# A change to a kernel

A Trainium2 kernel in raw Bass. Each change is traced through the code before it is run; then its result is given, and at the end why.

## The inputs

From the reference program:

~~~python
D_MODEL = 1024
BATCH = 1
SEQ = 512
DEPTH = 1
HEAD_DIM = 64
MOBA_HEADS = 8
MOBA_WIDTH = MOBA_HEADS * HEAD_DIM
MOBA_BLOCK = 256
MOBA_TOPK = 3
MOBA_Q_BLOCK = 64
ALIBI_MAX = 8.0
GLA_HEADS = 4
GLA_DK = 64
GLA_DV = 128
GLA_KEY_WIDTH = GLA_HEADS * GLA_DK
GLA_VAL_WIDTH = GLA_HEADS * GLA_DV
GLA_GATE_RANK = 16
GLA_GATE_TAU = 16.0
GLA_CHUNK = 64
MIX_WIDTH = MOBA_WIDTH + GLA_VAL_WIDTH
PROJ_WIDTH = 3 * MOBA_WIDTH + 2 * GLA_KEY_WIDTH + 2 * GLA_VAL_WIDTH + GLA_GATE_RANK
N_EXPERTS = 32
TOP_K = 4
D_EXPERT = D_MODEL
SWIGLU_ALPHA = 1.702
SWIGLU_LIMIT = 7.0
MOE_ROW_BLOCK = 128
PLE_DIM = 256
EPS = 1e-6
kernel_name = 'hybrid_moba_gla_moe_ple'
_drawn_inputs = setup_inputs
def setup_inputs(seed: int = 0) -> dict:
    key = jax.random.key(seed)
    ks = jax.random.split(key, 19)
    L = DEPTH
    def nrm(k, shape, scale):
        return jax.random.normal(k, shape, jnp.float32) * scale
    return {
        'x': nrm(ks[0], (BATCH, SEQ, D_MODEL), 1.0),
        'p': nrm(ks[1], (DEPTH, BATCH, SEQ, PLE_DIM), 1.0),
        'g_mix': 1.0 + nrm(ks[2], (L, D_MODEL), 0.01),
        'w_in': nrm(ks[3], (L, D_MODEL, PROJ_WIDTH), D_MODEL ** -0.5),
        'w_gla_gate': nrm(ks[4], (L, GLA_GATE_RANK, GLA_KEY_WIDTH), GLA_GATE_RANK ** -0.5),
        'b_gla_gate': nrm(ks[5], (L, GLA_KEY_WIDTH), 0.1),
        'g_gla_norm': 1.0 + nrm(ks[6], (L, GLA_DV), 0.01),
        'w_out': nrm(ks[7], (L, MIX_WIDTH, D_MODEL), MIX_WIDTH ** -0.5),
        'g_ffn': 1.0 + nrm(ks[8], (L, D_MODEL), 0.01),
        'w_router': nrm(ks[9], (L, D_MODEL, N_EXPERTS), D_MODEL ** -0.5),
        'b_router': nrm(ks[10], (L, N_EXPERTS), 0.01),
        'w1': nrm(ks[11], (L, N_EXPERTS, D_MODEL, 2 * D_EXPERT), D_MODEL ** -0.5),
        'b1': nrm(ks[12], (L, N_EXPERTS, 2 * D_EXPERT), 0.01),
        'w2': nrm(ks[13], (L, N_EXPERTS, D_EXPERT, D_MODEL), D_EXPERT ** -0.5),
        'b2': nrm(ks[14], (L, N_EXPERTS, D_MODEL), 0.01),
        'w_ple_gate': nrm(ks[15], (L, D_MODEL, D_MODEL), D_MODEL ** -0.5),
        'w_ple_proj': nrm(ks[16], (L, PLE_DIM, D_MODEL), PLE_DIM ** -0.5),
        'g_ple': 1.0 + nrm(ks[17], (L, D_MODEL), 0.01),
        'g_final': 1.0 + nrm(ks[18], (D_MODEL,), 0.01),
    }
def setup_inputs(seed=0):
    import zlib
    import numpy as np
    out = dict(_drawn_inputs(seed))
    spreads = {}
    factors = {'g_gla_norm': 12.562,
     'b1': 25.215,
     'b2': 96.544,
     'g_ple': 200.0,
     'g_final': 199.029,
     'g_mix': 2.981,
     'g_ffn': 11.529,
     'b_router': 13.264}
    for name, (base, spread) in spreads.items():
        noise = np.random.default_rng([zlib.crc32(name.encode()), seed]).standard_normal(out[name].shape)
        drawn = base * np.exp(spread * noise) if base else spread * noise
        out[name] = __import__('jax').numpy.asarray(drawn.astype(out[name].dtype))
    for name, factor in factors.items():
        out[name] = (out[name] * factor).astype(out[name].dtype)
    return out
~~~

## The kernel

This version passes the check below. Parts that the changes do not touch are left out, as marked.

~~~python
from contextlib import ExitStack
import concourse.bass as bass
from concourse import mybir
F32 = mybir.dt.float32
I32 = mybir.dt.int32
U32 = mybir.dt.uint32
U8 = mybir.dt.uint8
F32R = mybir.dt.float32r
ALU = mybir.AluOpType
ACT = mybir.ActivationFunctionType
AX = mybir.AxisListType
P = 128
SEQ = 512
D = 1024
NT = SEQ // P
NC = D // P
# ... lines 17 to 23 left out
TOPK = 4
CAP = 96
NEXTRA = SEQ * TOPK // CAP
NBLK = NE + NEXTRA
# ... lines 28 to 32 left out
MASKED = -1.0e30
NK = 12
# ... lines 35 to 40 stand in the diff
GPARTS = 4
def hybrid_layer(nc, x, p, g_mix, w_in, w_gla_gate, b_gla_gate, g_gla_norm, w_out, g_ffn, w_router, b_router,
                 w1, b1, w2, b2, w_ple_gate, w_ple_proj, g_ple, g_final, out):
    ctx = ExitStack()
    with ctx:
        def sb(name, shape, dt=F32):
            return ctx.enter_context(nc.sbuf_tensor(name, shape, dt))
        def sem(name):
            return ctx.enter_context(nc.semaphore(name))
        f_rows = nc.dram_tensor("f_rows", (SEQ + CAP, D), F32, kind="Internal").ap()
        y_sums = nc.dram_tensor("y_sums", (NZ * CAP, D), F32, kind="Internal").ap()
        def scope(*shapes):
            with ExitStack() as held_here:
# ... lines 54 to 59 stand in the diff
            n = 1
            for s in shape:
# ... lines 62 to 81 left out
        actT = sb("actT", [P, NC, SEQ])
        b1raw = actT[:].rearrange("p c n -> p (c n)")[:, 0:512]
        b2s = actT[:].rearrange("p c n -> p (c n)")[CAP:P, 3 * D:4 * D]
        YR = actT[:].rearrange("p c n -> p (c n)")[0:CAP, 3 * D:4 * D]
        ident = sb("ident", [P, P])
        before = sb("before", [P, P])
# ... lines 88 to 92 left out
        vc = sb("vc", [P, 19])
# ... lines 94 to 129 left out
        dist, chunk_ok, wag, wgate, wr, AT, OMS, M, wst = scope(
            ("dist", [P, 1280], F32),
            ("chunk_ok", [P, GH, P], U8),
            ("wag", [P, NC, RANK], F32), ("wgate", [RANK, 256], F32), ("wr", [P, NC, NE], F32),
            ("AT", [P, 512], F32), ("OMS", [P, 512], F32), ("M", [P, 6656], F32),
            ("wst", [P, 2, NC, 512], F32))
        AT, OMS = AT[:], OMS[:]
        wide = OMS.rearrange("p (t e) -> p t e", t=NT)
# ... lines 138 to 143 stand in the diff
        pleo = wst[:, 1, :, :].rearrange("p a b -> p (a b)").rearrange("p (t n) -> p t n", t=NT)
        Pm = M[:, 0:2048].rearrange("p (b n) -> p b n", b=4)
# ... lines 146 to 159 left out
        BB, _, HIDr, HIDTh, HIDTl, T1, T2, SIG, XG, XTh, XTl, W45, _, sel = scope(
            ("BB", [P, D], F32R), ("skip7", [P, 2048], F32),
            ("HIDr", [CAP, D], F32),
            ("HIDTh", [P, NC, CAP], F32R), ("HIDTl", [P, NC, CAP], F32R),
            ("T1", [CAP, 512], F32), ("T2", [CAP, 512], F32), ("SIG", [CAP, 512], F32),
            ("XG", [CAP, D], F32),
            ("XTh", [P, NC, CAP], F32R), ("XTl", [P, NC, CAP], F32R),
# ... lines 167 to 169 left out
        _, tables = scope(("skipR", [P, D], F32), ("tables", [P, NT * TOPK, NBLK + NEXTRA], F32))
# ... lines 171 to 175 left out
        TL, = scope(("TL", [P, 9728], F32))
        _, h2Th, h2Tl = scope(("skip8", [P, 4096], F32), ("h2Th", [P, 2, NC, P], F32R), ("h2Tl", [P, 2, NC, P], F32R))
# ... lines 178 to 180 left out
        actf = actT[:].rearrange("p c n -> p (c n)")
        gple = actf[:, 0:D]
        _, acc3 = scope(("skip9", [P, XT_AT], F32), ("acc3", [P, D], F32))
# ... lines 184 to 188 left out
        ps = ctx.enter_context(nc.psum_tensor("ps", [P, 8, 512], F32))
# ... lines 190 to 197 left out
        wst_in = [sem("wst_in0"), sem("wst_in1")]
# ... lines 199 to 213 left out
        p_hi = sem("p_hi")
        p_lo = sem("p_lo")
# ... lines 216 to 229 left out
        st_ready = sem("st_ready")
# ... lines 231 to 245 left out
        go_rs = sem("go_rs")
        on_ready = sem("on_ready")
# ... lines 248 to 253 stand in the diff
        h_ms = sem("h_ms")
        h_rs = sem("h_rs")
# ... lines 256 to 278 left out
        xg_in = sem("xg_in")
# ... lines 280 to 289 left out
        w_lo = sem("w_lo")
# ... lines 291 to 354 left out
        def load_chunk(sp, b, k, e, slot=None):
            if k in (4, 5, 10, 11):
                f = 512 + 256 * (k - 4) if k < 6 else 256 * (k - 10)
                src = w2[0, bass.ds(e, 1), f:f + 256, :]
            else:
                c, n = 256 * (k % 6), 1024 * (k // 6)
                src = w1[0, bass.ds(e, 1), c:c + 256, n:n + 1024]
            slot = k % WRING if slot is None else slot
            sp.dma_start(w_slot(slot).rearrange("p (c n) -> p c n", c=2),
                         src.rearrange("o (c p) n -> p (o c) n", p=P)).then_inc(w_in_s[slot], 16)
        def load_expert(sp, b, e, before_e):
            for k in range(NK):
                sp.wait_ge(w_lo, chunks(0, k + 6) if first_block(b - 1) and k < 4 else b * NK + (k - 7))
                load_chunk(sp, b, k, before_e if k in (4, 5) else e)
# ... lines 369 to 377 left out
        def _(sp):
            for t in range(NT):
                sp.dma_start(H[:, t], x[0, t * P:(t + 1) * P, :]).then_inc(x_in[t], 16)
            for i in range(6):
                if i >= 1:
                    sp.wait_ge(p_lo, 4 * i)
                sp.dma_start(wst[:, 0], w_in_v[:, :, CH[i][1]:CH[i][1] + 512]).then_inc(wst_in[0], 16)
# ... lines 385 to 388 left out
            for n in range(2):
                if n == 0:
                    sp.wait_ge(p_lo, 24)
                else:
                    sp.wait_ge(proj, NGRP)
                    for t in range(NT):
                        sp.dma_start(H[:, t], x[0, t * P:(t + 1) * P, :]).then_inc(x_back, 16)
# ... lines 396 to 416 stand in the diff
            for k in range(10, NK):
                load_chunk(sp, 0, k, 0)
# ... lines 419 to 429 left out
            for k in (4, 5):
                sp.wait_ge(w_lo, (n + NE) * NK + (k - 11))
                load_chunk(sp, n + NE, k, last_e, k - 4)
            for g in range(4):
                sp.wait_ge(w_lo, (n + NE) * NK + (g - 5))
# ... lines 435 to 440 left out
            sp.wait_ge(w_lo, (n + NE) * NK + (-1))
# ... lines 442 to 448 left out
        def _(pool):
# ... lines 450 to 491 left out
            for h in range(GH):
                lo = 64 * (1 - h % 2)
# ... lines 494 to 508 left out
            def gather(b):
                if b > 0:
                    pool.wait_ge(xt_done, b)
                pool.indirect_dma_start(XG[:], None, f_rows, bass.IndirectOffsetOnAxis(ap=row_of[:, b:b + 1].bitcast(U32), axis=0)).then_inc(xg_in, 16)
# ... lines 513 to 532 left out
            def scale_ple(i):
# ... lines 534 to 538 left out
                pool.tensor_tensor(pleo[:, t, n], pleo[:, t, n], gple[:, n], ALU.mult).then_inc(ple_scaled, 1)
# ... lines 540 to 551 left out
            pool.wait_ge(w_lo, (n + NE) * NK - 1)
# ... lines 553 to 559 left out
        def _(act):
# ... lines 561 to 568 left out
            act.activation(wagh[:], wag[:], ACT.Copy).then_inc(wag_hi, 1)
            act.wait_ge(turned_out, 1)
            for g in range(NC):
                act.wait_ge(proj, g + 1)
                act.activation(aTh[:, g], ps[:, g], ACT.Copy, scale=vc[:, g:g + 1]).then_inc(proj_out, 1)
            def upper(i):
                act.wait_ge(wst_in[0], 16 * (i + 1))
                for k in range(4):
# ... lines 577 to 582 left out
                    act.activation(PWh[:, 2 * k:2 * k + 2], wst[:, 0, 2 * k:2 * k + 2], ACT.Copy).then_inc(p_hi, 1)
                    if i == 0 and k == 2:
                        evac(GRP_AG, agT)
            def evac(g, dst, scale=1.0):
                act.wait_ge(proj, g + 1)
                act.activation(dst, ps[0:dst.shape[0], g % 4], ACT.Copy, scale=scale).then_inc(proj_out, 1)
            upper(0)
            for hp in range(2):
                act.wait_ge(proj, GRP_GATE + hp + 1)
                act.activation(G[:, hp], ps[:, (GRP_GATE + hp) % 4], ACT.Identity, bias=vc[:, 16 + hp:17 + hp]).then_inc(proj_out, 1)
# ... lines 593 to 620 left out
            for hp in range(2):
                act.wait_ge(proj, GRP["ktok"] + hp + 1)
                act.activation(ktok[:, :, hp * P:(hp + 1) * P], ps[:, (GRP["ktok"] + hp) % 4].rearrange("p (t f) -> p t f", t=NT),
                               ACT.Copy).then_inc(proj_out, 1)
            for t in range(NT):
# ... lines 626 to 631 stand in the diff
                if t >= 1:
                    act.wait_ge(rg_ready, t)
                else:
# ... lines 635 to 640 stand in the diff
                act.activation(Pm[:, u % 4, 0:n], Pm[:, u % 4, 0:n], ACT.Exp, bias=nmax[:, u:u + 1],
                               accum_out=rsum[:, u:u + 1]).then_inc(p_exp, 1)
            def pt_copy(u):
# ... lines 644 to 647 left out
                act.activation(PTs[:, u % 2, 0:n], ps[:, 6 + u % 2, 0:n], ACT.Copy).then_inc(pt_out, 1)
# ... lines 649 to 658 left out
            for t in range(NT):
                for j in range(MH // 2 + 1):
# ... lines 661 to 666 stand in the diff
                    if j == 1:
                        act.wait_ge(go_done, t + 1)
                        if t >= 1:
                            act.wait_ge(tg_done, t)
                        act.activation(ON, ps[:, 1], ACT.Square).then_inc(go_sq, 1)
# ... lines 672 to 681 stand in the diff
                if tail_k is not None:
                    act.wait_ge(w_in_s[k - 4], b * 32 + 16)
                    act.wait_ge(piece_used, b * NK + (k - 9))
                    act.activation(HL[:, k % HRING, 0], w_slot(k - 4), ACT.Copy).then_inc(w_hi, 1)
                    return
                act.wait_ge(w_in_s[k % WRING], landed(b, k))
# ... lines 688 to 697 stand in the diff
            act.wait_ge(e_in, 1)
            act.activation(ex4[:], ex4[:], ACT.Exp).then_inc(e_out, 1)
# ... lines 700 to 705 stand in the diff
            def ple_square(t):
                act.wait_ge(pp_done, t + 1)
                act.activation(pleo[:, t], ple_rows(t), ACT.Square, accum_out=ss[:, 7:8]).then_inc(pp_ss, 1)
            def ple_scale(t):
                act.wait_ge(pp_rs, t + 1)
                act.activation(pleo[:, t], ple_rows(t), ACT.Copy, scale=rstd[:, 5:6]).then_inc(pp_out, 1)
            def move_out(b, h):
                act.wait_ge(th_done, b * 2 + (h + 1))
                act.activation(HIDTh[:, 4 * h:4 * h + 4], ps[:, 2 * h, 0:4 * CAP].rearrange("p (f j) -> p f j", f=4),
                               ACT.Copy).then_inc(hth_out, 1)
# ... lines 716 to 718 left out
            def split_x(b):
# ... lines 720 to 722 left out
                act.activation(halves(XTh[:]), ps[:, 6:8, 0:4 * CAP], ACT.Copy).then_inc(xh_ready, 1)
            def choose_bias(b):
# ... lines 725 to 728 left out
                act.activation(sel[:], pair[:, bass.ds(b, 1)].to_broadcast([P, CAP]), ACT.Copy).then_inc(sel_ready, 1)
            def store_y(b, used, second=False):
                act.wait_ge(gcol_ready, b + 1)
                act.activation(gcol[:], slot_gate[:, bass.ds(b, 1)], ACT.Copy).then_inc(gcol_ready, 1)
# ... lines 733 to 736 left out
                for i in range(2):
                    act.activation(YR[:, i * 512:(i + 1) * 512], ps[0:CAP, 4 + i], ACT.Copy, scale=gcol[:]).then_inc(yr_out, 1)
            def expert_block(b, second=False):
                split_hi(b, 0)
                split_x(b)
                split_hi(b, 1)
# ... lines 743 to 773 left out
            act.activation(slot_gate[:], ps[0:CAP, 5, 0:NBLK + NEXTRA], ACT.Copy).then_inc(slot_gates_out, 1)
            act.wait_ge(gt_done, 1)
            act.activation(GT, ps[CAP:P, 4], ACT.Copy).then_inc(gt_out, 1)
# ... lines 777 to 790 left out
            def gate_hi(g):
                act.wait_ge(w_in_s[2 + g], (n + NE) * 32 + (16 if g < 2 else 0))
                act.wait_ge(piece_used, (n + NE) * NK + (g - 3))
                act.activation(HL[:, (2 + g) % HRING, 0], w_slot(2 + g), ACT.Copy).then_inc(w_hi, 1)
# ... lines 795 to 798 left out
            for i in range(2):
                act.activation(YR[:, i * 512:(i + 1) * 512], ps[0:CAP, 4 + i], ACT.Copy).then_inc(last_out, 1)
            gate_hi(3)
            def tail_norm(t):
                for i, (lo, hi) in enumerate(tail_parts(t)):
# ... lines 804 to 806 left out
                    act.activation(OUTB[:, t % 2, lo:hi], H[:, t, lo:hi], ACT.Square, accum_out=sst[:, t + i:t + i + 1]).then_inc(h3_ss, 1)
            def h2_turned(t):
                for i in range(2):
# ... lines 810 to 812 left out
                    act.activation(h2Th[:, t % 2, 4 * i:4 * i + 4], ps[:, 6 + i].rearrange("p (c q) -> p c q", c=4), ACT.Copy).then_inc(h2h_out, 1)
            h2_turned(0)
            for t in range(NT):
# ... lines 816 to 818 left out
                for i, (lo, hi) in enumerate(tail_parts(t)):
                    act.wait_ge(gm_done, 2 * t + hi // 512)
                    if t >= 2:
                        act.wait_ge(h3_ready, t - 1)
                    act.activation(SG[:, t % 2, lo:hi], ps[:, a:a + 2].rearrange("p a n -> p (a n)")[:, lo:hi], ACT.Sigmoid).then_inc(gm_sig, 1)
# ... lines 824 to 827 left out
        def _(pe):
# ... lines 829 to 855 left out
            for i, (name, _) in enumerate(CH):
                if name == "v":
# ... lines 858 to 865 left out
                    for c in range(7):
                        t, r = c // 2, GC * (c % 2)
                        bank, at = 4 + c % 2 + 2 * (t // 2), 256 * (t % 2)
                        for h in range(GH):
                            lo = 64 * (h % 2)
                            last = pe.matmul(ps[lo:lo + 64, bank, at + (h // 2) * P:at + (h // 2 + 1) * P],
# ... lines 872 to 874 left out
                for j in range(4):
                    g = GRP[name] + j
                    pe.wait_ge(proj_out, g - 3)
                    for c in range(NC):
                        if j == 0 and c % 2 == 0:
                            pe.wait_ge(p_lo, 4 * i + c // 2 + 1)
                        if name in ("qk_g", "q", "k"):
                            cols = slice(j * P, (j + 1) * P)
                            pairs = [(PWh[:, c, cols], aTh[:, c]), (PWh[:, c, cols], aTl[:, c]), (PWl[:, c, cols], aTh[:, c])]
                        else:
                            rows = slice(j * P, (j + 1) * P)
                            pairs = [(aTh[:, c, rows], PWh[:, c]), (aTh[:, c, rows], PWl[:, c]), (aTl[:, c, rows], PWh[:, c])]
                        for m, (l, r) in enumerate(pairs):
                            last = pe.matmul(ps[:, g % 4], l, r, start=(c == 0 and m == 0), stop=(c == NC - 1 and m == 2))
# ... lines 889 to 891 left out
            def mix_out(t, n, c):
                last_tile = t == NT - 1
# ... lines 894 to 914 stand in the diff
                    last = pe.transpose(ps[:, TURN_BANK[i], c * P:(c + 1) * P], H[:, t, (4 * i + c) * P:(4 * i + c + 1) * P], ident[:])
                last.then_inc(ft_done, 1)
            def router(t):
                pe.wait_ge(ft_out, 2 * t + 2)
                pe.wait_ge(wr_ready, 1)
                for c in range(NC):
                    last = pe.matmul(ps[:, 2, 0:NE], actT[:, c, t * P:(t + 1) * P], wr[:, c], start=(c == 0), stop=(c == NC - 1))
# ... lines 922 to 926 left out
            for t in range(NT):
                tt = slice(t * P, (t + 1) * P)
# ... lines 929 to 935 left out
                for j in range(MH // 2 + 2):
                    if j < MH // 2:
# ... lines 938 to 940 left out
                        else:
                            pe.wait_ge(st_ready, 14)
                        for i in range(2):
                            lo = 64 * i
                            pe.matmul(ps[:, 4 + i, 0:(t + 1) * P], qT[lo:lo + 64, j, tt], kT[lo:lo + 64, j, 0:(t + 1) * P],
                                      start=True, stop=True).then_inc(s_done, 1)
                    if j >= 2:
# ... lines 948 to 954 stand in the diff
                                last = pe.matmul(ps[64 * i:64 * i + 64, 0, p0 * P:(p0 + 1) * P], v_[:, k, h * 64:(h + 1) * 64],
                                                 PTs[:, h % 2, k * P:(k + 1) * P], start=(k == 0), stop=(k == t))
# ... lines 957 to 960 left out
                    if t >= 1:
                        for c in MIX_STEPS[j]:
                            mix_out(t - 1, c // NC, c % NC)
# ... lines 964 to 971 left out
                    if j == 1:
# ... lines 973 to 979 left out
                                             start=False, stop=True)
# ... lines 981 to 988 stand in the diff
                            last = pe.transpose(ps[:, 2, c * P:(c + 1) * P], ON[:, c * P:(c + 1) * P], ident[:])
# ... lines 990 to 1005 left out
            for c in range(NC):
# ... lines 1007 to 1060 left out
            def turn_x(b):
                pe.wait_ge(xg_in, b * 16 + 16)
# ... lines 1063 to 1065 left out
            def w1_chunk(b, k):
                h, s = k // 6, k % HRING
                pe.wait_ge(w_lo, chunks(b, k))
# ... lines 1069 to 1090 left out
            def w2_chunk(b, h, j, k, ready):
                s = k % HRING
                pe.wait_ge(w_lo, ready)
# ... lines 1094 to 1199 left out
        def _(dve):
# ... lines 1201 to 1208 left out
            dve.tensor_copy(vc[:], ps[:, 7, 0:19]).then_inc(turned_out, 1)
            def norm_x(t):
                dve.wait_ge(rstd_ready, t + 1)
                dve.tensor_scalar(xs[:, t], H[:, t], rstd[:, t:t + 1], None, ALU.mult).then_inc(xs_ready, 1)
# ... lines 1213 to 1218 left out
            dve.tensor_tensor(wagl[:], wag[:], wagh[:].bitcast(F32), ALU.subtract).then_inc(wag_lo, 1)
            norm_x(NT - 1)
            for g in range(NC):
                dve.wait_ge(proj_out, g + 1)
                dve.scalar_tensor_tensor(out=aTl[:, g], in0=ps[:, g], scalar=vc[:, g:g + 1], in1=aTh[:, g].bitcast(F32),
                                         op0=ALU.mult, op1=ALU.subtract).then_inc(at_lo, 1)
            def rest(i):
                for k in range(4):
                    c = slice(2 * k, 2 * k + 2)
                    dve.wait_ge(p_hi, 4 * i + k + 1)
                    dve.tensor_tensor(PWl[:, c], wst[:, 0, c], PWh[:, c].bitcast(F32), ALU.subtract).then_inc(p_lo, 1)
# ... lines 1230 to 1234 left out
            dve.tensor_tensor(wr[:], wr[:], vc[:, 8:16].unsqueeze(2).to_broadcast([P, NC, NE]), ALU.mult).then_inc(wr_ready, 1)
# ... lines 1236 to 1238 left out
            link(dve.tensor_tensor(G, G, tmpG, ALU.subtract))
            dve.wait_ge(consts, 4)
            for hp in range(2):
                dve.tensor_tensor_scan(G[:, hp], keep, G[:, hp], 0.0, ALU.mult, ALU.add).then_inc(g_ready, 1)
            dve.wait_ge(g_ready, 2)
            for hp in range(2):
                gv = G[:, hp].rearrange("p (c s) -> p c s", s=GC)
                dve.tensor_tensor(ktail[:, hp].rearrange("p (c s) -> p c s", s=GC), gv[:, :, GC - 1:GC].to_broadcast([P, 8, GC]), gv,
                                  ALU.subtract).then_inc(dg_ready, 1)
# ... lines 1248 to 1250 left out
            for h in range(GH):
                lo = 64 * (h % 2)
                dve.tensor_tensor(qz[lo:lo + 64, h], qraw[lo:lo + 64, h // 2], eG[lo:lo + 64, h // 2], ALU.mult).then_inc(gla_kq, 1)
            dve.wait_ge(eg_neg, 1)
            for hp in range(2):
                dve.tensor_tensor(kd[:, hp], kraw[:, hp], tmpG[:, hp], ALU.mult).then_inc(gla_kq, 1)
            rest(2)
            dve.wait_ge(dg_exp, 1)
            for hp in range(2):
                dve.tensor_tensor(ktail[:, hp], ktail[:, hp], kraw[:, hp], ALU.mult).then_inc(kt_ready, 1)
# ... lines 1261 to 1264 left out
            for c in range(7):
                bank, at = 4 + c % 2 + 2 * (c // 4), 256 * ((c // 2) % 2)
                if c >= 1:
                    dve.wait_ge(st_ready, 2 * c)
                for hp in range(2):
                    dve.scalar_tensor_tensor(out=st[:, c + 1, hp], in0=st[:, c, hp], scalar=eG[:, hp, c * GC + GC - 1:c * GC + GC],
                                             in1=ps[:, bank, at + hp * P:at + (hp + 1) * P], op0=ALU.mult, op1=ALU.add).then_inc(st_ready, 1)
            rest(5)
            for t in range(NT):
# ... lines 1274 to 1279 stand in the diff
                    dve.wait_ge(x_back, 16 * NT)
                dve.tensor_tensor(H[:, t, n * 512:(n + 1) * 512], H[:, t, n * 512:(n + 1) * 512], ps[:, bank], ALU.add).then_inc(h_ready, 1)
# ... lines 1282 to 1284 left out
            def ffn_rows(t):
# ... lines 1286 to 1288 left out
                dve.scalar_tensor_tensor(out=F, in0=H[:, t], scalar=rstd[:, 4:5], in1=gffn, op0=ALU.mult, op1=ALU.mult).then_inc(f_ready, 1)
            def half_turned(t, i, count):
                dve.wait_ge(ft_done, count)
                dve.tensor_copy(actT[:, 4 * i:4 * i + 4, t * P:(t + 1) * P], ps[:, TURN_BANK[i]].rearrange("p (c q) -> p c q", c=4)).then_inc(ft_out, 1)
            def logits(t):
                dve.wait_ge(lg_done, t + 1)
                dve.scalar_tensor_tensor(out=L[:, t], in0=ps[:, 2, 0:NE], scalar=rstd[:, 4:5], in1=b_all[:], op0=ALU.mult,
                                         op1=ALU.add).then_inc(lg_out, 1)
# ... lines 1297 to 1305 stand in the diff
                link(dve.reciprocal(rinv[:, u:u + 2], rsum[:, u:u + 2]))
                for i in (u, u + 1):
                    dve.tensor_scalar(Pm[:, i % 4, 0:n], Pm[:, i % 4, 0:n], rinv[:, i:i + 1], None, ALU.mult).then_inc(p_scaled, 1)
            dve.wait_ge(consts, 17)
            for t in range(NT):
# ... lines 1311 to 1315 left out
                for h in range(MH):
# ... lines 1317 to 1320 left out
                    dve.scalar_tensor_tensor(out=Pm[:, u % 4, 0:n], in0=dist[:, dbase[t]:dbase[t] + n], scalar=slope[h],
                                             in1=ps[:, 4 + h % 2, 0:n], op0=ALU.mult, op1=ALU.add).then_inc(s_masked, 1)
                    dve.wait_ge(s_masked, u + 1)
# ... lines 1324 to 1329 stand in the diff
                        add_mix(t - 1, 0)
                    if h == 4:
                        dve.wait_ge(go_sq, t + 1)
                        link(dve.tensor_reduce(ssg[:], ON.rearrange("p (h v) -> p h v", h=GH), AX.X, ALU.add))
                        dve.tensor_scalar(ssg[:], ssg[:], 1.0 / P, EPS, ALU.mult, ALU.add).then_inc(go_ss, 1)
                    if h == 5:
                        dve.wait_ge(go_rs, t + 1)
                        link(dve.tensor_tensor(ON.rearrange("p (h v) -> p h v", h=GH), ps[:, 1].rearrange("p (h v) -> p h v", h=GH),
                                               rsg[:].unsqueeze(2).to_broadcast([P, GH, P]), ALU.mult))
                        dve.wait_ge(rg_ready, NT)
                        dve.tensor_tensor(ON, ON, rg[:, t], ALU.mult).then_inc(on_ready, 1)
# ... lines 1341 to 1350 stand in the diff
            def split_lo(b, k, ready=None):
                dve.wait_ge(w_hi, chunks(b, k) if ready is None else ready)
                dve.tensor_tensor(HL[:, k % HRING, 1], w_slot(k if ready is None else k - 4), HL[:, k % HRING, 0].bitcast(F32), ALU.subtract).then_inc(w_lo, 1)
# ... lines 1354 to 1364 left out
            def swiglu(b, h):
                dve.wait_ge(moe_step, b * 4 + (2 * h + 1))
                dve.wait_ge(glu_min, b * 2 + (h + 1))
                dve.scalar_tensor_tensor(out=T2[:], in0=T2[:], scalar=1.0, in1=T1[:], op0=ALU.add, op1=ALU.mult).then_inc(moe_step, 1)
# ... lines 1369 to 1372 left out
                dve.tensor_tensor(HIDr[:, h * 512:(h + 1) * 512], T2[:], SIG[:], ALU.mult).then_inc(hid_ready, 1)
            def rest_hidden(b, h):
                dve.wait_ge(hth_out, b * 2 + (h + 1))
                dve.tensor_tensor(HIDTl[:, 4 * h:4 * h + 4], ps[:, 2 * h, 0:4 * CAP].rearrange("p (f j) -> p f j", f=4),
                                  HIDTh[:, 4 * h:4 * h + 4].bitcast(F32), ALU.subtract).then_inc(htl_out, 1)
            def second_half(b):
                split_lo(b, 6)
                clamp(b, 0)
                split_lo(b, 7)
                swiglu(b, 0)
                for k in range(8, 11):
                    split_lo(b, k)
                rest_hidden(b, 0)
                split_lo(b, 11)
            def expert_block(b):
                split_lo(b, 0)
# ... lines 1389 to 1395 left out
                split_lo(b, 5)
# ... lines 1397 to 1400 left out
            def experts_of(t0, t1):
                a = slice(t0 * TOPK, t1 * TOPK)
# ... lines 1403 to 1406 left out
            def token_rows(t0, t1):
                for t in range(t0, t1):
                    a = slice(t * TOPK, (t + 1) * TOPK)
                    ins = dve.tensor_scalar(oh_tok[:, a], oh[:, a], tok[:, t:t + 1], None, ALU.mult)
                link(ins)
            def ranks(t0, t1, src):
                for t in range(t0, t1):
                    a = slice(t * TOPK, (t + 1) * TOPK)
                    ins = dve.tensor_tensor(prod[:, a], oh[:, a], src[:, t:t + 1].to_broadcast([P, TOPK, NE]), ALU.mult)
                link(ins)
                a = slice(t0 * TOPK, t1 * TOPK)
# ... lines 1418 to 1429 left out
            token_rows(0, T3)
            add_mix(T3, 0, 5)
            dve.wait_ge(rank_done, 1)
            link(dve.tensor_copy(Jm[:, 0:T3], ps[:, 7, 0:T3 * NE].rearrange("p (t e) -> p t e", t=T3)))
            ranks(0, T3, Jm)
            split_lo(0, 0)
            half_turned(T3, 0, 2 * T3 + 1)
            add_mix(T3, 1, 4)
            half_turned(T3, 1, 2 * T3 + 2)
            ffn_mean(T3)
            ffn_rows(T3)
# ... lines 1441 to 1448 left out
            dve.tensor_tensor(ex4[:], top8[:, :, 0:TOPK], top8[:, :, 0:1].to_broadcast([P, NT, TOPK]), ALU.subtract).then_inc(e_in, 1)
# ... lines 1450 to 1453 left out
            def rows_from(sums, dst):
                link(dve.tensor_scalar(none[:, 0:dst.shape[1]], sums, 0.0, tok[0:CAP, NT:NT + 1], ALU.is_equal, ALU.mult))
# ... lines 1456 to 1460 left out
            link(dve.tensor_tensor(gate[:], ex4[:], s4[:].unsqueeze(2).to_broadcast([P, NT, TOPK]), ALU.mult))
            link(dve.tensor_scalar(extra[:], cnt[:], CAP + 0.5, None, ALU.is_gt))
            for j in range(2, MAXFULL + 1):
                link(dve.scalar_tensor_tensor(out=extra[:], in0=cnt[:], scalar=j * CAP + 0.5, in1=extra[:], op0=ALU.is_gt, op1=ALU.add))
            link(dve.tensor_tensor_scan(xend[:], ones[:, 0:NE], extra[:], 0.0, ALU.mult, ALU.add))
            dve.wait_ge(x_asked, 1)
            split_lo(0, 1)
            dve.wait_ge(bb_hi, 1)
            dve.tensor_tensor(BB[:, 512:D], b1raw, BB[:, 0:512].bitcast(F32), ALU.subtract).then_inc(bb_ready, 1)
            rest_x(0)
            split_lo(0, 2)
            split_lo(0, 3)
            link(dve.tensor_tensor(xbase[:], xend[:], extra[:], ALU.subtract))
            link(dve.tensor_tensor(xbase[:], xbase[:], it_b[:, 0:NE], ALU.subtract))
# ... lines 1475 to 1486 left out
            link(dve.scalar_tensor_tensor(out=Jm, in0=full, scalar=-float(CAP), in1=Jm, op0=ALU.mult, op1=ALU.add))
            link(dve.tensor_tensor(has, has, xbase[:].unsqueeze(1).to_broadcast([P, NT, NE]), ALU.mult))
            link(dve.tensor_tensor(has, has, full, ALU.add))
            link(dve.tensor_tensor(has, has, it_b[:, 0:NE].unsqueeze(1).to_broadcast([P, NT, NE]), ALU.add))
            for src, dst in ((has, Bs), (Jm, Js)):
                for t in range(NT):
                    pr = dve.tensor_tensor(prod[:, t * TOPK:(t + 1) * TOPK], oh[:, t * TOPK:(t + 1) * TOPK],
                                           src[:, t:t + 1].to_broadcast([P, TOPK, NE]), ALU.mult)
                link(pr)
                link(dve.tensor_reduce(dst[:], prod, AX.X, ALU.add))
            split_lo(0, 8)
# ... lines 1498 to 1500 left out
            for t in range(NT):
                a = slice(t * TOPK, (t + 1) * TOPK)
                pr = dve.tensor_scalar(tables[:, a, NBLK:NBLK + NEXTRA], tables[:, a, NE:NBLK], tok[:, t:t + 1], None, ALU.mult)
            link(pr)
            link(dve.tensor_tensor(tables[:, :, 0:NBLK], tables[:, :, 0:NBLK], gates.to_broadcast([P, A, NBLK]), ALU.mult))
# ... lines 1506 to 1534 left out
            dve.tensor_scalar(slot_tok, tok_row, last_slot[:, 0:1], last_slot[:, 1:2], ALU.is_equal, ALU.mult).then_inc(slot_tok_ready, 1)
            split_lo(n + NE, 5, (n + NE) * NK)
            def gate_lo(g):
                dve.wait_ge(w_hi, (n + NE) * NK + (g + 1))
                dve.tensor_tensor(HL[:, (2 + g) % HRING, 1], w_slot(2 + g), HL[:, (2 + g) % HRING, 0].bitcast(F32), ALU.subtract).then_inc(gate_split, 1)
# ... lines 1540 to 1546 left out
            def rest_h2(t):
                for i in range(2):
                    dve.wait_ge(h2h_out, 2 * t + i + 1)
                    dve.tensor_tensor(h2Tl[:, t % 2, 4 * i:4 * i + 4], ps[:, 6 + i].rearrange("p (c q) -> p c q", c=4),
                                      h2Th[:, t % 2, 4 * i:4 * i + 4].bitcast(F32), ALU.subtract).then_inc(h2l_out, 1)
            def tail(t):
                for i, (lo, hi) in enumerate(tail_parts(t)):
# ... lines 1554 to 1557 left out
                    dve.tensor_tensor(H[:, t, lo:hi], H[:, t, lo:hi], SG[:, t % 2, lo:hi], ALU.add).then_inc(h3_ready, 1)
            def last_norm(t):
# ... lines 1560 to 1562 left out
                else:
                    link(mean(7, sst[:, t:t + 1]))
                    dve.wait_ge(h3_ss, t + 2)
                    dve.scalar_tensor_tensor(out=ss[:, 6:7], in0=sst[:, t + 1:t + 2], scalar=1.0 / D, in1=ss[:, 7:8],
                                             op0=ALU.mult, op1=ALU.add).then_inc(h3_ms, 1)
# ... lines 1568 to 1570 left out
                dve.scalar_tensor_tensor(out=OUTB[:, t % 2], in0=H[:, t], scalar=rstd[:, 6:7], in1=gfin, op0=ALU.mult,
                                         op1=ALU.mult).then_inc(o_ready, 1)
# ... lines 1573 to 1610 left out
~~~

## The check

Each version is built for the chip and then run in the instruction-level simulator with its race detector on. The run must end, and the outputs must be finite and agree with the reference within bounds. A version can fail by a data race, a semaphore race, a deadlock, NaN or inf, wrong values, a read of memory that it has not written, or a refusal by the build. The simulator fills memory that was never written with NaN and refuses most reads of bytes that still belong to an earlier tile.

## Change 1, to the kernel above

~~~diff
--- before.py
+++ after.py
@@ -35,6 +35,7 @@
 WRING = 6
 HRING = 4
 PLE = 256
+WST_AT = 9728
 NZ = -(-(SEQ + CAP) // CAP)
 XT_AT = 8192
 FIRST = [0, 1, 2, 3, 8, 6, 7, 9, 10, 11]
@@ -54,6 +55,8 @@
                 return [held_here.enter_context(nc.sbuf_tensor(name, shape, dt)) for name, shape, dt in shapes]
         aTl, _, PWh, aTh = scope(("aTl", [P, NC, SEQ], F32R), ("skip0", [P, 24576 - NC * SEQ], F32),
                                  ("PWh", [P, NC, 512], F32R), ("aTh", [P, NC, SEQ], F32R))
+        _, woH0, _, mTl = scope(("skipA", [P, 18432], F32), ("woH0", [P, NC, 512], F32R), ("skipB", [P, 1024], F32), ("mTl", [P, NC, P], F32R))
+        woH = [woH0, aTl]
         _, HL = scope(("skip3", [P, 8192], F32), ("HL", [P, HRING, 2, 2048], F32R))
         W = sb("W", [P, 24576])
         def in_w(at, *shape):
@@ -138,6 +141,7 @@
         Gd = wide[:, :, CAP:P]
         _, wagh, wagl, _, PWl = scope(("skip1", [P, 3712], F32), ("wagh", [P, NC, RANK], F32R), ("wagl", [P, NC, RANK], F32R),
                                       ("skip2", [P, 9856], F32), ("PWl", [P, NC, 512], F32R))
+        _, woL = scope(("skipC", [P, WST_AT], F32), ("woL", [P, 2, NC, 512], F32R))
         wpp = wst[:, 0, 0:4, :].rearrange("p a b -> p (a b)").rearrange("p (c n) -> p c n", c=2)
         prow = wst[:, 0, 4:6, :].rearrange("p a b -> p (a b)").rearrange("p (t n) -> p t n", t=NT)
         pT = wst[:, 0, 6:8, :]
@@ -248,6 +252,7 @@
         tm_out = sem("tm_out")
         tg_done = sem("tg_done")
         tg_out = sem("tg_out")
+        mix_lo = sem("mix_lo")
         wo_done = sem("wo_done")
         h_ready = sem("h_ready")
         h_ss = sem("h_ss")
@@ -396,21 +401,20 @@
                     sp.wait_ge(rg_ready, NT)
                     sp.dma_start(gffn, g_ffn[0].partition_broadcast(P)).then_inc(gffn_in, 16)
                 sp.dma_start(wst[:, n], wo_v[:, :, n * 512:(n + 1) * 512]).then_inc(wst_in[n], 16)
-            for k in range(2):
-                load_chunk(sp, 0, k, 0)
             sp.wait_ge(s_done, NT * MH)
             for k in range(2, 4):
                 load_chunk(sp, 0, k, 0)
-            sp.wait_ge(wo_done, 2 * NT - 1)
+            sp.wait_ge(wo_done, 2 * NT)
+            for k in range(2):
+                load_chunk(sp, 0, k, 0)
             sp.dma_start(wpp, w_ple_proj[0].rearrange("(c p) n -> p c n", p=P)).then_inc(ple_ld, 16)
             sp.dma_start(prow, p[0, 0].rearrange("(t p) n -> p t n", p=P)).then_inc(ple_ld, 16)
-            sp.wait_ge(w_lo, 1)
-            load_chunk(sp, 0, 6, 0)
             sp.wait_ge(lg_done, NT)
             for r in range(4):
                 sp.dma_start(b1raw[r * NE:(r + 1) * NE, :], b1[0, :, r * 512:(r + 1) * 512]).then_inc(bias_in, 16)
             sp.dma_start(b2s, b2[0]).then_inc(b2_in, 16)
-            for k in range(7, 10):
+            sp.wait_ge(xg_in, 16)
+            for k in range(6, 10):
                 sp.wait_ge(w_lo, k - 5)
                 load_chunk(sp, 0, k, 0)
             sp.wait_ge(pp_done, NT)
@@ -626,6 +630,13 @@
                 if t == 3:
                     upper(5)
                 evac(GRP["v"] + t, v_[:, t])
+            def wo_upper(k):
+                n, c = k // 4, slice(2 * (k % 4), 2 * (k % 4) + 2)
+                if k == 0:
+                    act.wait_ge(st_ready, 14)
+                if k % 4 == 0:
+                    act.wait_ge(wst_in[n], (112, 16)[n])
+                act.activation(woH[n][:, c], wst[:, n, c], ACT.Copy).then_inc(p_hi, 1)
             for t in range(NT):
                 g = GRP["r"] + t
                 act.wait_ge(proj, g + 1)
@@ -635,6 +646,9 @@
                     act.wait_ge(gla_kq, 6)
                 act.activation(rg[:, t], ps[:, g % 4], ACT.Copy).then_inc(sig_r, 1)
                 act.activation(tmpG[:, 0], ps[:, g % 4], ACT.Sigmoid).then_inc(proj_out, 1)
+                if t >= 2:
+                    for k in (2 * t - 4, 2 * t - 3):
+                        wo_upper(k)
             def expo(u):
                 act.wait_ge(m_ready, u + 1)
                 n = (u // MH + 1) * P
@@ -661,6 +675,8 @@
                     for i in (2 * j, 2 * j + 1):
                         if j < MH // 2:
                             expo(t * MH + i)
+                        if t == 0 and j in (2, 3):
+                            wo_upper(i)
                     for i in (2 * j - 2, 2 * j - 1):
                         if j >= 1:
                             pt_copy(t * MH + i)
@@ -672,10 +688,10 @@
                     if t >= 1 and j == MH // 2 - 1:
                         h_square(t - 1)
                 act.wait_ge(tg_done, t + 1)
-                act.activation(actT[:, 4:8, t * P:(t + 1) * P], ps[:, 2].rearrange("p (c q) -> p c q", c=4), ACT.Copy,
+                act.activation(aTh[:, 4:8, t * P:(t + 1) * P], ps[:, 2].rearrange("p (c q) -> p c q", c=4), ACT.Copy,
                                scale=vc[:, 18:19]).then_inc(tg_out, 1)
                 act.wait_ge(pv_done, (t + 1) * MH)
-                act.activation(actT[:, 0:4, t * P:(t + 1) * P], ps[:, 0].rearrange("p (c q) -> p c q", c=4), ACT.Copy).then_inc(tm_out, 1)
+                act.activation(aTh[:, 0:4, t * P:(t + 1) * P], ps[:, 0].rearrange("p (c q) -> p c q", c=4), ACT.Copy).then_inc(tm_out, 1)
                 if t >= 1:
                     store_f(t - 1)
             def split_hi(b, k, tail_k=None):
@@ -688,10 +704,10 @@
                 if not first_block(b) or k >= 4:
                     act.wait_ge(piece_used, chunks_before(b, k))
                 act.activation(HL[:, k % HRING, 0], w_slot(k), ACT.Copy).then_inc(w_hi, 1)
-            for k in range(4):
-                split_hi(0, k)
             h_square(NT - 1)
             store_f(NT - 1)
+            for k in range(2):
+                split_hi(0, k)
             for c in range(2):
                 act.wait_ge(pt2_done, c + 1)
                 act.activation(pT[:, c], ps[:, 4 + c], ACT.Copy).then_inc(pt2_out, 1)
@@ -700,6 +716,8 @@
             act.activation(gcol[:], tok[0:CAP, 0:1], ACT.Sigmoid).then_inc(gcol_ready, 1)
             act.wait_ge(bias_in, 64)
             act.activation(BB[:, 0:512], b1raw, ACT.Copy).then_inc(bb_hi, 1)
+            for k in range(2, 4):
+                split_hi(0, k)
             def ple_rows(t):
                 a = 2 + 2 * (t % 2)
                 return ps[:, a:a + 2].rearrange("p a n -> p (a n)")
@@ -894,21 +912,24 @@
                 first_c, last_c = (4, 3) if last_tile and n == 0 else (0, NC - 1)
                 bank = 5 - n if last_tile else 3
                 if c == first_c:
-                    pe.wait_ge(wst_in[n], (112, 16)[n])
-                    pe.wait_ge(tg_out, t + 1)
+                    pe.wait_ge(mix_lo, 2 * t + 1)
                     if last_tile:
                         pe.wait_ge(s_masked, NT * MH)
                     elif 2 * t + n >= 1:
                         pe.wait_ge(h_ready, 2 * t + n)
                 if c == 0:
-                    pe.wait_ge(tm_out, t + 1)
-                last = pe.matmul(ps[:, bank], actT[:, c, t * P:(t + 1) * P], wst[:, n, c], start=(c == first_c), stop=(c == last_c))
+                    pe.wait_ge(mix_lo, 2 * t + 2)
+                if t == 0 and c % 2 == 0:
+                    pe.wait_ge(p_lo, 24 + 4 * n + c // 2 + 1)
+                hi, lo = aTh[:, c, t * P:(t + 1) * P], mTl[:, c]
+                for m, (l, r) in enumerate(((hi, woH[n][:, c]), (hi, woL[:, n, c]), (lo, woH[n][:, c]))):
+                    last = pe.matmul(ps[:, bank], l, r, start=(c == first_c and m == 0), stop=(c == last_c and m == 2))
                 if c == last_c:
                     last.then_inc(wo_done, 1)
             def turn_h(t, i):
                 pe.wait_ge(h_ready, 2 * t + i + 1)
                 if i == 0:
-                    pe.wait_ge(tg_out, min(t + 2, NT))
+                    pe.wait_ge(mix_lo, 2 * min(t + 2, NT) - 1)
                 else:
                     pe.wait_ge(on_ready, min(t + 2, NT))
                 for c in range(4):
@@ -948,7 +969,7 @@
                         p0 = j - 2
                         pe.wait_ge(pt_out, t * MH + 2 * p0 + 2)
                         if t >= 1 and p0 == 0:
-                            pe.wait_ge(tm_out, t)
+                            pe.wait_ge(mix_lo, 2 * t)
                         for k in range(t + 1):
                             for i in range(2):
                                 h = 2 * p0 + i
@@ -981,8 +1002,6 @@
                         last.then_inc(go_done, 1)
                     if j == MH // 2:
                         pe.wait_ge(on_ready, t + 1)
-                        if t >= 1:
-                            pe.wait_ge(tg_out, t)
                         if t >= 2:
                             pe.wait_ge(lg_out, t - 1)
                         for c in range(4):
@@ -1274,6 +1293,12 @@
                 dve.wait_ge(proj_out, GRP["r"] + t + 1)
                 dve.wait_ge(sig_r, t + 1)
                 dve.tensor_tensor(rg[:, t], rg[:, t], tmpG[:, 0], ALU.mult).then_inc(rg_ready, 1)
+            def wo_lower(k):
+                n, c = k // 4, slice(2 * (k % 4), 2 * (k % 4) + 2)
+                dve.wait_ge(p_hi, 24 + k + 1)
+                dve.tensor_tensor(woL[:, n, c], wst[:, n, c], woH[n][:, c].bitcast(F32), ALU.subtract).then_inc(p_lo, 1)
+            for k in range(2):
+                wo_lower(k)
             def add_mix(t, n, bank=3):
                 dve.wait_ge(wo_done, 2 * t + n + 1)
                 if t == 0:
@@ -1297,9 +1322,18 @@
                 dve.wait_ge(lg_out, t + 1)
                 link(dve.max(top8[:, t], L[:, t]))
                 link(dve.max_index(idx8[:, t], top8[:, t], L[:, t]))
+            def rest_gla(t):
+                dve.wait_ge(tg_out, t + 1)
+                dve.scalar_tensor_tensor(out=mTl[:, 4:8], in0=ps[:, 2].rearrange("p (c q) -> p c q", c=4), scalar=vc[:, 18:19],
+                                         in1=aTh[:, 4:8, t * P:(t + 1) * P].bitcast(F32), op0=ALU.mult, op1=ALU.subtract).then_inc(mix_lo, 1)
+            def rest_mha(t):
+                dve.wait_ge(tm_out, t + 1)
+                dve.tensor_tensor(mTl[:, 0:4], ps[:, 0].rearrange("p (c q) -> p c q", c=4),
+                                  aTh[:, 0:4, t * P:(t + 1) * P].bitcast(F32), ALU.subtract).then_inc(mix_lo, 1)
             def ffn_turned(t):
-                for i in (1, 0):
-                    half_turned(t, i, 2 * t + 2 - i)
+                half_turned(t, 1, 2 * t + 1)
+                rest_mha(t + 1)
+                half_turned(t, 0, 2 * t + 2)
             def scale_pair(u):
                 n = (u // MH + 1) * P
                 dve.wait_ge(p_exp, u + 2)
@@ -1324,6 +1358,10 @@
                     dve.tensor_reduce(nmax[:, u:u + 1], Pm[:, u % 4, 0:n], AX.X, ALU.max, negate=True).then_inc(m_ready, 1)
                     if h % 2 == 1 and h >= 3:
                         scale_pair(u - 3)
+                    if t == 0 and h in (3, 5):
+                        wo_lower(2 + h // 4)
+                    if t == 1 and h in (0, 1):
+                        wo_lower(6 + h)
                     if t >= 2 and h == 1:
                         logits(t - 2)
                     if t >= 1 and h == 3:
@@ -1341,10 +1379,15 @@
                     if t >= 1 and h == 7:
                         add_mix(t - 1, 1)
                 scale_pair(t * MH + MH - 2)
+                rest_gla(t)
                 if t >= 1:
                     ffn_mean(t - 1)
+                    ffn_turned(t - 1)
                     ffn_rows(t - 1)
-                    ffn_turned(t - 1)
+                else:
+                    for k in range(4, 6):
+                        wo_lower(k)
+                    rest_mha(t)
             def rest_x(b):
                 dve.wait_ge(xh_ready, b + 1)
                 dve.tensor_tensor(halves(XTl[:]), ps[:, 6:8, 0:4 * CAP], halves(XTh[:]).bitcast(F32), ALU.subtract).then_inc(xl_ready, 1)
~~~

### Trace

1. Hunks in order.
 - Constant `WST_AT = 9728`.
 - New overlays `woH0` and `mTl`, with `woH = [woH0, aTl]`.
 - New overlay `woL`.
 - New semaphore `mix_lo`.
 - SP: chunks 0 and 1 move behind `wo_done >= 2*NT`; chunk 6 moves behind `xg_in >= 16`.
 - ACT: `wo_upper` (increments `p_hi`) is called in the r loop and at t=0.
 - ACT: mix outputs go to `aTh` instead of `actT`.
 - ACT: `split_hi(0, 0..1)` moves behind `h_square(NT - 1)` and `store_f(NT - 1)`; `split_hi(0, 2..3)` moves behind `bb_hi`.
 - PE: `mix_out` becomes three matmuls per c, waiting on `mix_lo` and `p_lo`; `turn_h` and the PV wait change to `mix_lo`; one `tg_out` wait is removed.
 - DVE: `wo_lower`, `rest_gla` and `rest_mha` are added; `ffn_turned` is reordered and now precedes `ffn_rows`.

2. Addresses, in fp32 words from the start of W. `woH0` is 18432..22528 and `mTl` is 23552..24576. HL is 8192..24576 at 4096 words a slot, so `woH0` lies under HL slots 2 and 3, and `mTl` under slot 3. `aTl` is 0..4096. Do later HL writes hit live weights? `split_hi(0, 2)` now follows `act.wait_ge(bias_in, 64)`. SP issues that DMA after `sp.wait_ge(wo_done, 2 * NT)`, so all mix matmuls are over. `split_hi(0, 0..1)` writes 8192..16384, clear of both. What else lives in W at 18432 is in lines left out.

3. `woL` against `wst`. The scope sums to 1280+128+128+256+256+512+512+6656 = 9728, so `woL` is `wst` itself under float32r. `wo_lower` writes in place at identical addresses, after ACT's read by `dve.wait_ge(p_hi, 24 + k + 1)`. Same-address elementwise update is sound. `wpp` and `prow` reuse `wst[:, 0]` only after `wo_done` 8.

4. Counts. ACT calls k=0,1 at r t=2, k=2,3 at r t=3, k=4,5 at j=2 and k=6,7 at j=3, so `p_hi` runs 25..32 in order. DVE calls 0,1 before attention, 2 and 3 at h=3 and 5, 4 and 5 after t=0, and 6 and 7 at t=1 h=0,1. `p_lo` therefore reaches 32, and PE's largest need is 24+4+3+1 = 32. `p_lo >= 24` on SP comes from `rest(5)`, which DVE finishes before the rg loop, so `wo_upper(0)` waiting for `wst_in[0]` 112 is met.

5. `wo_upper(4)` waits for `wst_in[1] >= 16`. SP issues it after `proj` NGRP and `rg_ready` NT. The r loop on ACT is finished by then, and DVE's rg loop precedes attention. It is met.

6. `mix_lo`. DVE does `rest_gla(0)`, `rest_mha(0)`, then `rest_gla(1)`, `rest_mha(1)`, and so on, giving 1, 2, 3, 4 ... 8. PE's waits `2*t+1` and `2*t+2` match. Is `mTl` overwritten under a reader? `rest_gla(t)` follows `add_mix(t-1, 1)` at h=7, which waits for `wo_done` 2t, so the previous tile's matmuls are finished.

7. Removed `tg_out` wait at `j == MH // 2`. The bank 2 transposes wait for `on_ready >= t+1`. DVE signals that at h=5 of tile t, after waiting for its own `rest_gla(t-1)` inputs, which needed `tg_out` t. For completion of the DVE read itself, PE has already waited for `mix_lo` 2t at p0=0. That closes the bank.

8. Order of ACT's tail after the attention loop: `h_square(NT - 1)`, `store_f(NT - 1)`, and only then `split_hi(0, 0)`, which gives the first `w_hi` increment. Does DVE need `w_hi` before it can serve `h_square(3)`? DVE's untouched sequence reads:
 `add_mix(T3, 0, 5)`, `rank_done` wait, `ranks(0, T3, Jm)`, `split_lo(0, 0)`, `half_turned(T3, 0, ...)`, `add_mix(T3, 1, 4)`, `half_turned(T3, 1, ...)`, `ffn_mean(T3)`, `ffn_rows(T3)`.
 T3 is 3: `mix_out` gives the last tile `bank = 5 - n`, that is 5 and 4, the banks in these two calls.

9. `split_lo(0, 0)` begins with `dve.wait_ge(w_hi, chunks(b, k) ...)`, for the first chunk of the first block. The only earlier source of `w_hi` on ACT is `split_hi(0, 0)`. In the old order `split_hi(0, 0..3)` preceded `h_square(NT - 1)`, with chunks 0 and 1 loaded early, so DVE passed.

10. Now ACT. The body of `h_square` is in lines left out, but it is called once per tile and feeds a whole-row mean, so it needs `H[:, 3]` complete. Columns 512..1023 get their mix sum only in `add_mix(T3, 1, 4)`, after `split_lo(0, 0)`. `store_f(3)` confirms it independently: the F row of tile 3 is produced by `ffn_rows(T3)` with `.then_inc(f_ready, 1)`, printed still later on DVE. A store of tile 3's row to `f_rows` cannot go ahead of that without being wrong.

11. Can the loop be broken elsewhere? DVE waits for `w_hi` 1; ACT must first clear `h_square(3)` and `store_f(3)`; these need `h_ready` 8 and `f_ready` 4 from DVE, behind the blocked `split_lo(0, 0)`. DVE executes its waits in program order, since the Trainium skill describes its queue as strict FIFO. `wo_done` 8 is reachable; so chunk 0 lands, but ACT never gets to copy it. The cycle holds on every schedule.

12. Remaining places. SP's `xg_in >= 16` before chunk 6 depends on the gather, which lies behind the blocked point and adds no separate cycle: DVE reaches `x_asked` before any printed use of chunk 6. The other new operands are SBUF or a single PSUM input per DVE instruction, which is legal.

13. Weighing. Addresses, counts and bank reuse in the new mix path close. The moved `split_hi` calls close a cycle between ACT and DVE that is certain. The only unseen link is the exact wait inside `h_square` and `store_f`, and data flow demands it. The forecast is a deadlock after the last mix tile.

Verdict before the run: it deadlocks (chance of passing: 4 in 100).

### Result

The version deadlocked.

~~~text
DeadlockException: Deadlock detected!
simulate(): machine quiescent with 26 timeline(s) still parked — deadlock:
  core 0 I-1469: parked on SemWait { wait: SyncWait { sync_type: semaphore, id: 172, ant_name: Some("h_ready"), wait_mode: sem_ge_imm, wait_value: Some(8), wait_reg: None }, receive_overhead_ns: 4 }
  core 0 I-3262: parked on SemWait { wait: SyncWait { sync_type: semaphore, id: 179, ant_name: Some("ft_out"), wait_mode: sem_ge_imm, wait_value: Some(7), wait_reg: None }, receive_overhead_ns: 29 }
  core 0 I-4624: parked on SemWait { wait: SyncWait { sync_type: semaphore, id: 209, ant_name: Some("w_hi"), wait_mode: sem_ge_imm, wait_value: Some(1), wait_reg: None }, receive_overhead_ns: 7 }
[cut]
~~~

## Trying a fix

Steps 9 to 11 found it: the `w_hi` 1 wait is `split_lo(0, 0)`, and `h_ready` 8 fits `h_square(3)`. The `ft_out` 7 wait follows from the blocked `half_turned(T3, 0, ...)`. Moving `split_lo(0, 0)` behind `ffn_rows(T3)` keeps the new ACT order. The message is cut.

~~~diff
--- before.py
+++ after.py
@@ -1476,5 +1476,4 @@
             link(dve.tensor_copy(Jm[:, 0:T3], ps[:, 7, 0:T3 * NE].rearrange("p (t e) -> p t e", t=T3)))
             ranks(0, T3, Jm)
-            split_lo(0, 0)
             half_turned(T3, 0, 2 * T3 + 1)
             add_mix(T3, 1, 4)
@@ -1482,4 +1481,5 @@
             ffn_mean(T3)
             ffn_rows(T3)
+            split_lo(0, 0)
             logits(T3)
             experts_of(T3, NT).then_inc(mk_ready, 1)
~~~

DVE now supplies `h_ready` 8 and the last `f_ready` before it asks for `w_hi` 1, so ACT can pass `h_square(3)` and `store_f(3)`. The order of `w_lo` increments stays the same, and HL slot 0 touches neither `woH0` nor `mTl`. The risks are a left-out early wait for `w_lo` 1 and a race or second deadlock in the routing phase that this one hid. Neither shows in the printed lines, so passing is likely. Chance of passing: 82 in 100.

The patched version passed the check.

The run confirms that the cycle is gone and that the left-out wait the forecast feared closes no second one; it was not run on a chip. The patch cures the fault and keeps every line of the change. It gives up chunk 0's low split ahead of tile 3's last add, mean and F rows. Putting `split_hi(0, k)` for chunks 0 and 1 back before `h_square(NT - 1)` is another place, untested, and takes back part of the change.

## Why change 1 failed

The rule comes from code and message together: an engine does not pass an unmet wait, so a producer must not stand behind a wait that its consumer satisfies only after it has waited for that producer. Before the change, `split_hi(0, k)` preceded `h_square(NT - 1)` on ACT. A chip would be expected to hang too (not run): the Trainium skill's hang page lists an unsatisfiable set of semaphore waits as a cause.

The trace in hindsight. The forecast of a deadlock was right. Steps 8 to 11 decided it, and they hold. The overlay sums (9728; HL slots 2 and 3 under `woH0`) and the counts (`p_hi` 25..32, `mix_lo` 1..8, `p_lo` 32) recount correctly.

Step 10 inferred the wait of `h_square` from data flow because its body is left out; the message fits that, though it names no engine and `turn_h(3, 1)` on PE also waits for `h_ready` 8. `store_f(3)` was not reached in the failing run, so its wait on `f_ready` stays unshown. Step 12 on `xg_in` also rested partly on left-out lines; the patched version passes with only `split_lo(0, 0)` moved, so that wait closes no second cycle.

To carry over. When a change moves a producer later on one engine's queue, find each consumer's wait on the other engine, and check that what the producer now stands behind is not issued after that wait and does not depend on anything that is.
